# Two transformer layers with adaptive normalisation, four gated branches and SwiGLU

A Trainium2 kernel in Tile, and a series of changes to it. Each change is traced through the code, then its result is given.

The kernel runs two layers over 512 image and 256 context tokens: normalisation scaled by `mods`, pooling and attention branches merged by gates, `w_out`, a SwiGLU network in three parts and a final norm. A `Stream` runs generator jobs, and deferred callbacks and `ada` steps, which fill `mods`, are woven in between their yields. TensorE does most products as three matmuls on high and low halves (`mm3`); ScalarE and VectorE evacuate PSUM and do softmax and norm work, and the SP queue loads weights and `x`. Tiles share a few tags with fixed slot counts (`mm` 3, `sc` 2, `tr` 2, `pv` 1 in PSUM; one slot for each `x{k}`). Tile draws all semaphores from the order of accesses in the code, and a tag's slots are handed out in that same order.

## The inputs

The reference program's inputs, by name, type and shape:

~~~text
x: float32 [1, 512, 1024]
c: float32 [1, 1024]
ctx: float32 [1, 256, 1024]
c_ctx: float32 [1024]
ada_w: float32 [2, 1024, 6144]
ada_b: float32 [2, 6144]
norm1_g: float32 [2, 1024]
norm2_g: float32 [2, 1024]
w_in: float32 [2, 1024, 6048]
pool_w: float32 [2, 4, 64, 64]
pool_scale: float32 [2, 256]
na_rpb: float32 [2, 4, 15, 31]
swa_sink: float32 [2, 4]
mla_q_norm: float32 [2, 256]
mla_kv_norm: float32 [2, 128]
mla_w_uq: float32 [2, 256, 384]
mla_w_uk: float32 [2, 128, 4, 64]
mla_w_uv: float32 [2, 128, 4, 64]
w_branch: float32 [2, 4, 256, 1024]
w_out: float32 [2, 1024, 1024]
ffn_w1: float32 [2, 1024, 2816]
ffn_w3: float32 [2, 1024, 2816]
ffn_w2: float32 [2, 2816, 1024]
final_norm_g: float32 [1024]
~~~

## The kernel

This version passes the check below. Parts that the changes do not touch are left out, as marked.

~~~python
from collections import deque
from contextlib import ExitStack, nullcontext
import numpy as np
import concourse.bass as bass
import concourse.tile as tile
from concourse import mybir
from concourse.masks import make_identity
from concourse._compat import with_exitstack
F32 = mybir.dt.float32
F32R = mybir.dt.float32r
I32 = mybir.dt.int32
AF = mybir.ActivationFunctionType
ALU = mybir.AluOpType
AX = mybir.AxisListType
PSUM = bass.MemoryType.PSUM
DRAM = bass.MemoryType.DRAM
D = 1024
NX = 512
NC_ = 256
NT = NX + NC_
KD = D // 128
HID = 2816
NH = HID // 128
PARTS = (8, 7, 7)
GRID_W = 64
PADW = 47
MLA_SCALE = 96 ** -0.5
EPS = 1e-6
O_NA_K, O_NA_V, O_SWA_K, O_SWA_V, O_CKV, O_KR = 0, 256, 512, 640, 768, 896
O_NA_Q, O_SWA_Q, O_CQ, O_POOL, O_GATE = 928, 1184, 1440, 1696, 1952
PL = (0, NX)
PC = (NX, NT)
class Stream:
    def __init__(self):
        self.jobs, self.gen, self.job, self.late = deque(), None, None, []
# ... lines 36 to 39 left out
    def _load(self, job):
        if job["load"]:
            job["w"], job["load"] = job["load"](), None
    def defer(self, us, fn, key=None):
        self.late.append([us, fn, key])
    def need(self, *keys):
        while any(e[2] in keys for e in self.late):
            e = next(e for e in self.late if e[2] in keys)
            self.late.remove(e)
            e[1]()
    def flush(self):
        while self.late:
            self.late.pop(0)[1]()
    def step(self):
        if self.gen is None:
            if not self.jobs:
# ... lines 56 to 70 left out
        return us
    def until(self, job, late=True):
        while not job["done"]:
            self.step()
        if late:
            self.flush()
# ... lines 77 to 90 left out
def kernel_body(ctx: ExitStack, tc: tile.TileContext, a: dict, out: bass.AP):
    nc = tc.nc
    cp = ctx.enter_context(tc.tile_pool(name="cp", bufs=1))
    hp = ctx.enter_context(tc.tile_pool(name="hp", bufs=1))
    xp = ctx.enter_context(tc.tile_pool(name="xp", bufs=1))
    wp = ctx.enter_context(tc.tile_pool(name="wp", bufs=1))
    rp = ctx.enter_context(tc.tile_pool(name="rp", bufs=1))
    tp = ctx.enter_context(tc.tile_pool(name="tp", bufs=1))
    pp = ctx.enter_context(tc.tile_pool(name="pp", bufs=1, space=PSUM))
    dp = ctx.enter_context(tc.tile_pool(name="dp", bufs=1, space=DRAM))
    ctx.enter_context(tc.manual_schedule(engines={mybir.EngineType.SP}))
    RBUFS = {"q": 4, "k": 4, "v": 4, "y": 8, "c": 7}
    def big(tag, shape, dtype, name):
        return rp.tile(shape, dtype, tag=tag, name=name, bufs=RBUFS[tag])
    def tmp(shape, dtype, name):
        return tp.tile(shape, dtype, tag="t", name=name, bufs=7)
    def psum(tag, name, n=512):
        return pp.tile([128, 512], F32, tag=tag, name=name, bufs={"mm": 3, "sc": 2, "tr": 2, "pv": 1}[tag])[:, :n]
    def act_copy(o, i, scale=1.0):
        nc.scalar.activation(out=o, in_=i, func=AF.Copy, scale=scale)
    def sub_hi(o, i, hi):
        nc.vector.tensor_tensor(out=o, in0=i, in1=hi.bitcast(F32), op=ALU.subtract)
    def mm3(ps, ah, al, bh, bl, start, stop):
        nc.tensor.matmul(ps, ah, bh, start=start, stop=False)
        nc.tensor.matmul(ps, ah, bl, start=False, stop=False)
        return nc.tensor.matmul(ps, al, bh, start=False, stop=stop).ins
    def split_w(raw, shape, name, tiles=None):
        hi, lo = tiles or (wp.tile(shape, F32R, tag="w" + t, name=name + t, bufs=4) for t in ("hi", "lo"))
# ... lines 119 to 121 left out
    def load_w(src, shape, name, tiles=None):
        raw = wp.tile(shape, F32, tag="wraw", name=name + "r", bufs=3)
        nc.sync.dma_start(raw, src)
        return split_w(raw, shape, name, tiles)
    def slab(w, c0, name, r0=0, kn=KD, keep=None):
        out = []
        for k in range(0, kn, 4):
            n = min(4, kn - k)
            src = w[r0 + 128 * k:r0 + 128 * (k + n), c0:c0 + 128].rearrange("(k p) c -> p k c", p=128)
            tiles = [big(keep, [128, n, 128], F32R, name + t) for t in ("hi", "lo")] if keep else None
            out.append((*load_w(src, [128, n, 128], name, tiles), k, n))
        return out
    def block(src, shape, name):
        tiles = [wp.tile(shape, F32R, tag="wb" + t, name=name + t, bufs=2) for t in ("hi", "lo")]
        return load_w(src, shape, name, tiles)
    st = Stream()
    cur = {"ada": None, "cap": 6, "side": 0.0, "credit": 0.0, "groups": 0, "after": None, "lo": nc.gpsimd, "wants": (1.3, 2.0, 1.3, 1.4)}
    def mm_piece(ps, w, h, piece, step=4):
        kn = w[-1][2] + w[-1][3]
        s0, s1 = piece
        for hi, lo, k0, n in w:
            for j in range(n):
                hh, hl = h[k0 + j]
                cur["pe"] = mm3(ps, hi[:, j, :], lo[:, j, :], hh[:, s0:s1], hl[:, s0:s1], k0 + j == 0, k0 + j == kn - 1)
                if (j + 1) % step and j < n - 1:
                    continue
                cur["credit"] += cur["side"] * min(n, step) / 4
                while cur["credit"] >= 1:
                    cur["credit"] -= 1
                    if cur["groups"] + (cur["ada"] is not None) < cur["cap"]:
                        ada_run(1)
                yield min(n, step) * 3 * (s1 - s0) / 2400
    def together(ps, ws, piece):
        for us in zip(*(mm_piece(p, w, cur["h"], piece, 1) for p, w in zip(ps, ws))):
            yield sum(us)
    def feat_job(w, c0, name, pieces, post):
        def run(ws):
            for p in pieces:
                ps = psum("mm", "ps_" + name, p[1] - p[0])
                yield from mm_piece(ps, ws, cur["h"], p)
                post(ps, p)
        return st.add(run, lambda: slab(w, c0, name))
    ident = cp.tile([128, 128], F32, name="ident")
    make_identity(nc, ident)
    ones = cp.tile([128, 128], F32, name="ones")
    nc.vector.memset(ones, 1.0)
    quads = cp.tile([128, 128], F32, name="quads")
# ... lines 169 to 171 left out
    swm = cp.tile([128, 384], F32, name="swm")
    pedge = cp.tile([128, 2, 17], F32, name="pedge")
    sinkb = cp.tile([128, 2, 4], F32, name="sinkb")
    cols = cp.tile([128, 128], F32, name="cols")
    cols2 = cp.tile([128, 10], F32, name="cols2")
    mods = [cp.tile([128, 48, 2], F32, name=f"mod{l}") for l in range(2)]
    csp = cp.tile([128, KD, 4], F32R, name="csp")
    cs32 = cp.tile([128, KD, 2], F32, name="cs32")
    def c_ada(l, b):
        return cols[:, 48 * l + b:48 * l + b + 4]
# ... lines 182 to 184 left out
    def c_pool(l, i):
        return cols2[:, 2 * l + i:2 * l + i + 1]
# ... lines 187 to 189 left out
    def rows_of(src):
        return src.rearrange("l (r c) -> (l r) c", c=128)
# ... lines 192 to 220 left out
        def wide(v):
            return v.rearrange("p (b o) -> p b o", o=1).broadcast_to([128, 4, nj])
# ... lines 223 to 235 left out
    def ada_w(l, b0, k):
        return a["ada_w"][l][128 * k:128 * k + 128, 128 * b0:128 * b0 + 512]
    def ada_start():
# ... lines 239 to 241 left out
        def prepare(i):
# ... lines 243 to 248 left out
            w[i] = [rp.tile([128, 512], F32R, tag=t, name="ada" + t, bufs=3) for t in ("ph", "pl")]
# ... lines 250 to 257 left out
        for i, (b0, k) in enumerate(steps):
# ... lines 259 to 269 left out
            if k == KD - 1:
# ... lines 271 to 280 left out
                red = cp.tile([128, 4, 2], F32, tag="adared", name="adared", bufs=1)
# ... lines 282 to 284 left out
    def ada_rest():
        groups = [(0, b) for b in range(16, 48, 4)] + [(1, b) for b in range(0, 48, 4)]
        raws, loaded = {}, 0
        def load(n):
            nonlocal loaded
            while loaded < min(n, KD * len(groups)):
                (l, b0), k = groups[loaded // KD], loaded % KD
                raws[loaded] = rp.tile([128, 512], F32, tag=("p", "ph", "pl")[loaded // 3 % 3], name="adaraw", bufs=3)
# ... lines 293 to 302 left out
        for i in range(KD * len(groups)):
# ... lines 304 to 319 left out
            if k == KD - 1:
                part = cp.tile([128, 2, 16], F32, tag="adapart", name="adapart", bufs=1)
# ... lines 322 to 329 left out
    def ada_flush():
        if cur["ada"]:
            cur.pop("ada")()
            cur["ada"] = None
    def ada_all():
        yield from ada_start()
        yield from ada_rest()
    ada = ada_all()
    def ada_until(n):
        while cur["groups"] + (cur["ada"] is not None) < n:
            next(ada)
        ada_flush()
    def ada_run(n):
        for _ in range(n):
            if next(ada, 0) == 0:
                return
    def newton(src, n, mean, room=None):
        v, y, t = (cp.tile([128, 8], F32, tag=f"nw{c}", name=f"nw{c}", bufs=2)[:, :n] for c in "vyt")
        g = t
        if room is not None:
            y, g = room[:, 0:n], room[:, n:2 * n]
        V = nc.vector
        V.tensor_scalar(out=v, in0=src, scalar1=mean, scalar2=EPS, op0=ALU.mult, op1=ALU.add)
        V.tensor_scalar(out=g.bitcast(I32), in0=v.bitcast(I32), scalar1=1, scalar2=None, op0=ALU.logical_shift_right)
        V.tensor_scalar(out=y.bitcast(I32), in0=g.bitcast(I32), scalar1=-1, scalar2=0x5F3759DF, op0=ALU.mult, op1=ALU.add)
        for _ in range(3):
            V.scalar_tensor_tensor(out=t, in0=y, scalar=-0.5, in1=v, op0=ALU.mult, op1=ALU.mult)
            V.tensor_tensor(out=t, in0=t, in1=y, op=ALU.mult)
            V.scalar_tensor_tensor(out=y, in0=t, scalar=1.5, in1=y, op0=ALU.add, op1=ALU.mult)
        return y
    def newton_col(v):
        hv, y, t = (cp.tile([128, 1], F32, tag=f"nc{c}", name=f"nc{c}", bufs=2) for c in "vyt")
        V = nc.vector
        V.tensor_scalar(out=t.bitcast(I32), in0=v.bitcast(I32), scalar1=1, scalar2=None, op0=ALU.logical_shift_right)
        V.tensor_scalar(out=y.bitcast(I32), in0=t.bitcast(I32), scalar1=-1, scalar2=0x5F3759DF, op0=ALU.mult, op1=ALU.add)
        V.tensor_scalar(out=hv, in0=v, scalar1=-0.5, scalar2=None, op0=ALU.mult)
        for _ in range(3):
            V.tensor_scalar(out=t, in0=y, scalar1=y, scalar2=hv, op0=ALU.mult, op1=ALU.mult)
            V.tensor_scalar(out=y, in0=t, scalar1=1.5, scalar2=y, op0=ALU.add, op1=ALU.mult)
        return y
    def square_add(acc, src, first):
        if first:
            nc.scalar.activation(out=acc, in_=src, func=AF.Square)
        else:
            sq = tmp([128, src.shape[1]], F32, "nsq")
            nc.scalar.activation(out=sq, in_=src, func=AF.Square)
            nc.vector.tensor_tensor(out=acc, in0=acc, in1=sq, op=ALU.add)
    def rstd_diag(acc, n, mean, tag="tr"):
        nt = n // 128
        ps = psum(tag, "ps_ssq", 6 * nt)
        for t in range(nt):
            nc.tensor.matmul(ps[:, 2 * t:2 * t + 2], acc[:, 128 * t:128 * t + 128], ones[:, 0:2], start=True, stop=True)
        r = newton(ps[:, 0:2 * nt], 2 * nt, mean, ps[:, 2 * nt:6 * nt])
        dg = tmp([128, n], F32, "dg")
        for t in range(nt):
            i = nc.vector.tensor_scalar(out=dg[:, 128 * t:128 * t + 128], in0=ident, scalar1=r[:, 2 * t:2 * t + 1], scalar2=None, op0=ALU.mult)
        cur["last"] = i.ins
        return dg
    def rstd_rows(dg, n, tag="sc"):
        ps = psum(tag, "ps_rstd", n)
        nc.tensor.matmul(ps, ones, dg, start=True, stop=True)
        return ps
    class Norm:
        def __init__(self, l, which, n):
            self.b = (0, 8) if which == 1 else (24, 32)
            self.l = l
            self.acc = big("c", [128, n], F32, "acc")
            self.dg = {}
        def squares(self, m, piece):
            s0, s1 = piece
            square_add(self.acc[:, s0:s1], cur["x"][m][:, s0:s1], m == 0)
        def stats(self, piece):
            s0, s1 = piece
            self.dg[piece] = rstd_diag(self.acc[:, s0:s1], s1 - s0, 1.0 / D, "pv")
        def apply(self, piece):
            s0, s1 = piece
            n, cond = s1 - s0, 0 if s0 < NX else 1
            rstd = rstd_rows(self.dg[piece], n, "tr")
            for k in range(KD):
                sh, sc = (mods[self.l][:, b + k, cond:cond + 1] for b in self.b)
                t = psum("sc", "nh", n)
                nc.vector.scalar_tensor_tensor(out=t, in0=cur["x"][k][:, s0:s1], scalar=sc, in1=rstd, op0=ALU.mult, op1=ALU.mult)
                hh, hl = (t_[:, s0:s1] for t_ in cur["h"][k])
                nc.scalar.activation(out=hh, in_=t, func=AF.Identity, bias=sh)
                nc.vector.scalar_tensor_tensor(out=hl, in0=t, scalar=sh, in1=hh.bitcast(F32), op0=ALU.add, op1=ALU.subtract)
    def new_h(k0=0, k1=KD):
        return [(hp.tile([128, NT], F32R, name=f"hh{k}", tag=f"hh{k}"), hp.tile([128, NT], F32R, name=f"hl{k}", tag=f"hl{k}"))
                for k in range(k0, k1)]
    def new_x(name, n):
        return [xp.tile([128, n], F32, name=f"{name}{k}", tag=f"x{k}") for k in range(KD)]
# ... lines 420 to 422 left out
    def transposed(tiles, k, piece, name):
        s0, s1 = piece
        ps = psum("mm", name, s1 - s0)
        for t in range(s0 // 128, s1 // 128):
            nc.tensor.transpose(ps[:, 128 * t - s0:128 * t - s0 + 128], tiles[t][:, 128 * k:128 * k + 128], ident)
        return ps
# ... lines 429 to 440 left out
    for g in range(2):
        if g == 1:
            for k in range(3):
                raw = wp.tile([128, 416], F32, tag="wraw", name="tmr", bufs=3)
# ... lines 445 to 456 left out
    ssq = cp.tile([128, 12], F32, tag="ssq", name="ssq")
    ssum = cp.tile([128, 6], F32, tag="ssum", name="ssum")
# ... lines 459 to 504 left out
    for l in range(2):
# ... lines 506 to 509 left out
        TQ = NX if last else NT
        vst = dp.tile([NT, 384], F32, name=f"vst{l}")
        merged = [None] * KD
        mh = [None] * KD
        def pair(tag, n, name):
            return [big(tag, [128, n], F32R, name + t) for t in "hl"]
        kr = cp.tile([128, 6, 32], F32, name="kr", tag="kr")
        def tm_jobs():
            ps = []
            def load(k):
                if l == 0 and k < len(tm0):
                    raw = tm0[k]
                else:
                    raw = wp.tile([128, 416], F32, tag="wraw", name="tmr", bufs=3)
                    load_tm(raw, l, k)
                return split_w(raw, [128, 416], "tm")
            def run(k, w):
                if k == 0:
                    ps.extend(psum(("mm", "mm", "mm", "sc", "sc", "tr" if last else "pv")[t], "ps_tm", 416) for t in range(6))
                hh, hl = cur["h"][k]
                for t in range(6):
                    c = slice(128 * t, 128 * t + 128)
                    mm3(ps[t], hh[:, c], hl[:, c], w[0], w[1], k == 0, k == KD - 1)
                yield 18 * 416 / 2400
                if k == KD - 1:
                    for t in range(6):
                        v = tmp([128, 416], F32, "tmv")
                        act_copy(v, ps[t])
                        nc.vector.tensor_copy(kr[:, t, :], v[:, 384:416])
                        nc.scalar.dma_start(vst[128 * t:128 * t + 128, :], v[:, 0:384])
            return [st.add(lambda w, k=k: run(k, w), lambda k=k: load(k)) for k in range(KD)]
        def load_v(src_fn, wait, key):
# ... lines 542 to 549 left out
            def load():
                src_fn(raw.rearrange("p t h d -> p t (h d)"))
                st.defer(8.0, halves, key)
            st.defer(wait, load, key)
            return vs
        def na_v(pr, wait):
# ... lines 556 to 565 left out
        def pool_job(i, ys):
            y, w_ = [], []
            def weights():
                if not w_:
# ... lines 570 to 575 left out
                    w_.extend(cp.tile([128, 128], F32R, tag="pw" + t, name="pw" + t) for t in "hl")
# ... lines 577 to 629 left out
            def run(ws):
                ps = [psum("mm", "ps_pool") for _ in jobs]
                yield from together(ps, ws, PL)
                for p, (_, post) in zip(ps, jobs):
                    post(p, PL)
            return [st.add(run, lambda: [slab(w_in, c0, "pool", keep="y") for c0, _ in jobs])]
        def gate_job(i, y, m, before=None):
# ... lines 637 to 639 left out
            def run(w):
# ... lines 641 to 644 left out
                if i == 0:
                    merged[m] = xp.tile([128, TQ], F32, tag=f"x{m}", name="mg")
                if i == 3:
                    mh[m] = pair("qkvc"[m // 2], TQ, "mh")
                for s0, s1 in pieces:
# ... lines 650 to 655 left out
                    t = tmp([128, n], F32, "gt")
                    nc.scalar.activation(out=t, in_=pg, func=AF.Tanh, scale=0.5)
                    mg = merged[m][:, s0:s1]
                    if i == 0:
# ... lines 660 to 668 left out
        def stat(name):
            return cp.tile([128, 1], F32, tag=name, name=name, bufs=3)
        def p_tile():
            return rp.tile([128, NT], F32, tag="p", name="p", bufs=3)
        def neg(mx, scale=-1.0, other=None):
            nm = stat("nm")
            if other is None:
                nc.vector.tensor_scalar(out=nm, in0=mx, scalar1=scale, scalar2=None, op0=ALU.mult)
            else:
                nc.vector.tensor_scalar(out=nm, in0=mx, scalar1=other, scalar2=scale, op0=ALU.max, op1=ALU.mult)
            return nm
        def normalise(p, n, s):
            rs = stat("rs")
            nc.vector.reciprocal(rs, s)
            nc.vector.tensor_scalar(out=p[:, :n], in0=p[:, :n], scalar1=rs, scalar2=None, op0=ALU.mult)
        W_T0, W_T1, W_TR, W_PV = cur["wants"]
        def attend(heads):
            def turn(ps, ch, res):
# ... lines 687 to 692 left out
                for g0 in range(0, len(jobs), 4):
# ... lines 694 to 698 left out
                    ph, pl = (rp.tile([128, 512], F32R, tag=t, name=t, bufs=3)[:, :n] for t in ("ph", "pl"))
# ... lines 700 to 730 left out
        def two_heads(y, head_of, view):
            box = []
            def out(e, acc):
                if e == 0:
                    box.append(rp.tile([128, 256], F32, tag="yf", name="yf", bufs=2))
# ... lines 736 to 739 left out
                if e == 1:
                    dst, i = view(y[0], yf)
                    act_copy(dst, i)
                    sub_hi(view(y[1], yf)[0], i, dst)
            return [(*head_of(e), lambda acc, e=e: out(e, acc)) for e in range(2)]
        def nat_view(c0):
            return lambda t, f: (t[:, c0:c0 + 256], f)
# ... lines 747 to 752 left out
        FULL, LOW, HIGH = slice(0, 128), slice(0, 64), slice(64, 128)
        def ctx_att(score, v, e, sink=None, scale=1.0):
            def tile_p(i):
                s = psum("sc", "sc", 256)
                score(s, i)
                mx = stat("mx")
                nc.vector.tensor_reduce(out=mx, in_=s, axis=AX.X, op=ALU.max)
                nm = neg(mx, -scale, sink)
                p = p_tile()
                sm = stat("sm")
                nc.scalar.activation(out=p[:, :256], in_=s, func=AF.Exp, bias=nm, scale=scale, accum_out=sm)
                if sink is not None:
                    ex = stat("ex")
                    nc.scalar.activation(out=ex, in_=sink, func=AF.Exp, bias=nm)
                    nc.vector.tensor_scalar(out=sm, in0=sm, scalar1=ex, scalar2=None, op0=ALU.add)
                normalise(p, 256, sm)
                return p, None
            return ([lambda i=i: tile_p(i) for i in range(2)],
                    lambda ps: [(v[e][:, 4 + j, :], FULL, [(0, 128 * j), (1, 128 * j)]) for j in range(2)])
        def split_k(ps, piece, kd, kl, grid):
            s0, s1 = piece
            for e in range(2):
                r, o = slice(64 * e, 64 * e + 64), slice(64 - 64 * e, 128 - 64 * e)
                src, dst = ps[r], [t[r, s0:s1] for t in (kd[e], kl[e])]
                if grid and s0 == 0:
                    src = src.rearrange("p (r c) -> p c r", c=GRID_W)
                    dst = [t.rearrange("p (c r) -> p c r", r=8) for t in dst]
# ... lines 780 to 794 left out
        def new_k(n):
            return [big("k", [128, NT], F32R, "k") for _ in range(n)]
# ... lines 797 to 812 left out
        NA_BLK = ((0, 192, 0), (64, 256, 1), (192, 256, 1), (320, 192, 2))
# ... lines 814 to 826 left out
        def na_heads(pr, k, q, v, bias, y):
            kd, kl = k[0:2], k[2:4]
            def tile_p(e, b):
                st.need(f"bias{pr}")
                k0, nk, vv = NA_BLK[b]
                n = nk + NC_
                s = psum("sc", "sc")
                qk(s[:, :nk], q[e], 128 * b, kd[e], kl[e], k0, nk)
                qk(s[:, nk:n], q[e], 128 * b, kd[e], kl[e], NX, NC_)
                p = p_tile()
                m1, m2 = stat("mx"), stat("mx2")
                nc.vector.tensor_tensor_reduce(out=p[:, :nk], in0=s[:, :nk], in1=bias[e][:, vv].rearrange("p j r -> p (j r)")[:, :nk],
                                               scale=1.0, scalar=-3.0e38, op0=ALU.add, op1=ALU.max, accum_out=m1)
                nc.vector.tensor_reduce(out=m2, in_=s[:, nk:n], axis=AX.X, op=ALU.max)
                nm = neg(m1, -1.0, m2)
                s1, s2 = stat("sm"), stat("sm2")
                nc.scalar.activation(out=p[:, nk:n], in_=s[:, nk:n], func=AF.Exp, bias=nm, accum_out=s2)
                nc.scalar.activation(out=p[:, :nk], in_=p[:, :nk], func=AF.Exp, bias=nm, accum_out=s1)
                nc.vector.tensor_scalar(out=s1, in0=s1, scalar1=s2, scalar2=None, op0=ALU.add)
                normalise(p, n, s1)
                return p, None
            def vt(e, i):
                st.need(f"nav{pr}")
                return v[e][:, i, :]
            def of(e, half):
                def chunks(ps):
                    if half == 0:
                        return [(vt(e, 4), FULL, [(0, 192), (1, 256)]), (vt(e, 5), FULL, [(0, 320), (1, 384)]),
                                (vt(e, 0), FULL, [(0, 64), (1, 0)]), (vt(e, 1), FULL, [(1, 128)]), (vt(e, 3), LOW, [(0, 0)])]
                    return [(vt(e, 4), FULL, [(0, 256), (1, 192)]), (vt(e, 5), FULL, [(0, 384), (1, 320)]),
                            (vt(e, 2), FULL, [(0, 128), (1, 0)]), (vt(e, 1), FULL, [(0, 0)]), (vt(e, 3), HIGH, [(1, 64)])]
                return [lambda b=b: tile_p(e, b) for b in (2 * half, 2 * half + 1)], chunks
# ... lines 859 to 864 left out
        def rope_job(c0, name, pieces_, tab, post):
            def rotate(ps, piece):
# ... lines 867 to 872 left out
                nc.vector.tensor_tensor(out=f, in0=ps, in1=tab[0], op=ALU.mult)
                def rest():
                    nc.vector.tensor_tensor(out=t, in0=t, in1=tab[1], op=ALU.mult)
                    nc.vector.tensor_tensor(out=f, in0=f, in1=t, op=ALU.add)
# ... lines 877 to 893 left out
        def swa_heads(g, kd, kl, q, v, y):
            def tile_p(e, b):
                sink = sinkb[:, l, 2 * g + e:2 * g + e + 1]
                b0, b1 = max(b - 1, 0), min(b + 1, 3)
                nk = 128 * (b1 - b0 + 1)
                n = nk + NC_
                sl, sx = psum("sc", "sc", nk), psum("sc", "sc", NC_)
                qk(sl, q[e], 128 * b, kd, kl, 128 * b0, nk)
                qk(sx, q[e], 128 * b, kd, kl, NX, NC_)
                p = p_tile()
                m1, m2 = stat("mx"), stat("mx2")
                m0 = 0 if b else 128
                nc.vector.tensor_tensor_reduce(out=p[:, :nk], in0=sl, in1=swm[:, m0:m0 + nk], scale=1.0, scalar=-3.0e38,
                                               op0=ALU.add, op1=ALU.max, accum_out=m1)
                nc.vector.tensor_reduce(out=m2, in_=sx, axis=AX.X, op=ALU.max)
                nc.vector.tensor_scalar(out=m1, in0=m1, scalar1=sink, scalar2=m2, op0=ALU.max, op1=ALU.max)
                nm = neg(m1)
                s1, s2, ex = stat("sm"), stat("sm2"), stat("ex")
                nc.scalar.activation(out=p[:, nk:n], in_=sx, func=AF.Exp, bias=nm, accum_out=s2)
                nc.scalar.activation(out=p[:, :nk], in_=p[:, :nk], func=AF.Exp, bias=nm, accum_out=s1)
                nc.scalar.activation(out=ex, in_=sink, func=AF.Exp, bias=nm)
                nc.vector.tensor_scalar(out=s1, in0=s1, scalar1=s2, scalar2=ex, op0=ALU.add, op1=ALU.add)
                normalise(p, n, s1)
                return p, {**{j: 128 * (j - b0) for j in range(b0, b1 + 1)}, 4: nk, 5: nk + 128}
            def of(e, half):
                def chunks(ps):
                    order = (4, 5, 0, 1, 2) if half == 0 else (4, 5, 2, 3, 1)
                    st.need("swv")
                    return [(v[g][:, j, :], FULL, [(i, c[j]) for i, (_, c) in enumerate(ps) if j in c]) for j in order]
                return [lambda b=b: tile_p(e, b) for b in (2 * half, 2 * half + 1)], chunks
            heads = []
            for half in range(2):
                heads += two_heads(y, lambda e: of(e, half), nat_view(256 * half))
            if not last:
                heads += two_heads(y, lambda e: ctx_att(lambda ps, i: qk(ps, q[e], NX + 128 * i, kd, kl, NX, NC_), v, g,
                                                        sinkb[:, l, 2 * g + e:2 * g + e + 1]), nat_view(NX))
            return heads
        def slab_uq(pr):
            raw = wp.tile([128, 2, 2, 96], F32, tag="wraw", name="uqr", bufs=3)
            nc.sync.dma_start(raw.rearrange("p k h c -> p k (h c)"),
                              a["mla_w_uq"][l][:, 192 * pr:192 * pr + 192].rearrange("(k p) c -> p k c", p=128))
            wh, wl = (wp.tile([128, 2, 2, 128], F32R, name="wq" + t, tag="w" + t, bufs=4) for t in ("hi", "lo"))
# ... lines 936 to 953 left out
            def run(_):
                kt.extend([new_k(2), new_k(2)])
                for s0, s1 in (PL, PC):
                    ps = psum("sc", "ps_kr", s1 - s0)
                    for i in range(s0 // 128, s1 // 128):
                        nc.tensor.transpose(ps[0:32, 128 * i - s0:128 * i - s0 + 128], kr[:, i, :], ident)
                    act_copy(kt[0][0][64:96, s0:s1], ps[0:32])
                    sub_hi(kt[0][1][64:96, s0:s1], ps[0:32], kt[0][0][64:96, s0:s1])
                    for c in range(2):
                        nc.gpsimd.tensor_copy(kt[1][c][64:96, s0:s1], kt[0][c][64:96, s0:s1].bitcast(F32))
                    yield (s1 - s0) / 1200
            return st.add(run)
        def rms_jobs(c0, dst, pieces_, name):
            box, acc_ = [], {}
            def keep(i, ps, piece):
# ... lines 969 to 981 left out
                def stats():
                    dg = rstd_diag(acc, n, 1.0 / (128 * len(box)))
                    def rest():
                        rstd = rstd_rows(dg, n)
                        for j, b in enumerate(box):
                            hi, lo = (t[:, s0:s1] for t in b)
                            f = tmp([128, n], F32, "cf")
                            nc.vector.tensor_tensor(out=f, in0=hi.bitcast(F32), in1=lo.bitcast(F32), op=ALU.add)
                            nc.vector.scalar_tensor_tensor(out=f, in0=f, scalar=c_rms(l, len(box), j), in1=rstd, op0=ALU.mult, op1=ALU.mult)
                            act_copy(hi, f)
                            sub_hi(lo, f, hi)
                    st.defer(2.5, rest)
# ... lines 994 to 998 left out
            def run(wq):
                for e in range(2):
                    q = new_q()
                    qs.append(q)
                    for s0, s1 in pieces:
                        n = s1 - s0
                        ps = psum("tr", "ps_uq", n)
                        for k in range(2):
                            mm3(ps, wq[0][:, k, e, :], wq[1][:, k, e, :], cq[k][0][:, s0:s1], cq[k][1][:, s0:s1], k == 0, k == 1)
                        src = ps[0:96]
                        if s0 == 0:
                            f, t = tmp([128, 512], F32, "qf"), tmp([128, 512], F32, "qt")
                            nc.vector.tensor_tensor(out=f[0:96], in0=ps[0:96], in1=tab[0:96], op=ALU.mult)
                            nc.vector.tensor_tensor(out=t[64:96], in0=ps[96:128], in1=tab[96:128], op=ALU.mult)
                            nc.vector.tensor_tensor(out=f[64:96], in0=f[64:96], in1=t[64:96], op=ALU.add)
                            src = f[0:96]
                        act_copy(q[0][0:96, s0:s1], src)
                        sub_hi(q[1][0:96, s0:s1], src, q[0][0:96, s0:s1])
                        yield 6 * n / 2400
            return st.add(run, lambda: slab_uq(pr)), qs
        def mla_k_job(pr, ck, kt):
            def run(wk):
                for s0, s1 in (PL, PC):
                    ps = psum("mm", "ps_uk", s1 - s0)
                    mm3(ps, wk[0], wk[1], ck[0][:, s0:s1], ck[1][:, s0:s1], True, True)
                    for e in range(2):
                        r = slice(64 * e, 64 * e + 64)
                        act_copy(kt[e][0][0:64, s0:s1], ps[r])
                        sub_hi(kt[e][1][0:64, s0:s1], ps[r], kt[e][0][0:64, s0:s1])
                    yield 3 * (s1 - s0) / 2400
            return st.add(run, lambda: load_w(a["mla_w_uk"][l].rearrange("c h d -> c (h d)")[:, 128 * pr:128 * pr + 128], [128, 128], "uk"))
        def mla_v_job(ck, vs):
            def run(wv):
                vs.extend(big("v", [128, 6, 128], F32R, "v") for _ in range(4))
                for t0 in range(0, 6, 2):
                    ps = psum("sc", "ps_uv").rearrange("p (t c) -> p t c", t=2)
                    for t in range(2):
                        c = slice(128 * (t0 + t), 128 * (t0 + t) + 128)
                        mm3(ps[:, t, :], ck[0][:, c], ck[1][:, c], wv[0], wv[1], True, True)
                    for e in range(4):
                        act_copy(vs[e][:, t0:t0 + 2, 0:64], ps[:, :, 64 * e:64 * e + 64])
                    for e in range(4):
                        sub_hi(vs[e][:, t0:t0 + 2, 64:128], ps[:, :, 64 * e:64 * e + 64], vs[e][:, t0:t0 + 2, 0:64])
                    yield 6 * 256 / 2400
            return st.add(run, lambda: load_w(a["mla_w_uv"][l].rearrange("c h d -> c (h d)"), [128, 256], "uv"))
        def mla_heads(qs, kt, v, y):
# ... lines 1045 to 1047 left out
            def tile_p(e, b):
                sl, sx = psum("sc", "sc"), psum("sc", "sc", NC_)
                qk3(sl, e, 128 * b, 0, NX)
                qk3(sx, e, 128 * b, NX, NC_)
                m1, m2 = stat("mx"), stat("mx2")
                nc.vector.tensor_reduce(out=m1, in_=sl, axis=AX.X, op=ALU.max)
                nc.vector.tensor_reduce(out=m2, in_=sx, axis=AX.X, op=ALU.max)
                nm = neg(m1, -MLA_SCALE, m2)
                s1, s2 = stat("sm"), stat("sm2")
                p = p_tile()
                nc.scalar.activation(out=p[:, :NX], in_=sl, func=AF.Exp, bias=nm, scale=MLA_SCALE, accum_out=s1)
                nc.scalar.activation(out=p[:, NX:NT], in_=sx, func=AF.Exp, bias=nm, scale=MLA_SCALE, accum_out=s2)
                nc.vector.tensor_scalar(out=s1, in0=s1, scalar1=s2, scalar2=None, op0=ALU.add)
                normalise(p, NT, s1)
                return p, None
            def of(e, half):
                return ([lambda b=b: tile_p(e, b) for b in (2 * half, 2 * half + 1)],
                        lambda ps: [(v[e][:, j, :], FULL, [(0, 128 * j), (1, 128 * j)]) for j in (4, 5, 0, 1, 2, 3)])
            heads = []
            for half in range(2):
                heads += two_heads(y, lambda e: of(e, half), nat_view(256 * half))
            if not last:
                heads += two_heads(y, lambda e: ctx_att(lambda ps, i: qk3(ps, e, NX + 128 * i, NX, NC_), v, e, None, MLA_SCALE), nat_view(NX))
            return heads
        def mix():
# ... lines 1073 to 1159 left out
        def load_x(j):
            xq[j] = [big("c", [128, 3, 256], F32, "xq") for _ in range(2)]
            c = slice(256 * j, 256 * j + 256)
            tok = lambda n, t0, t1: a[n][0, 128 * t0:128 * t1, c].rearrange("(t p) c -> p t c", p=128)
            nc.sync.dma_start(xq[j][0], tok("x", 0, 3))
            nc.sync.dma_start(xq[j][1][:, 0:1, :], tok("x", 3, 4))
            nc.sync.dma_start(xq[j][1][:, 1:3, :], tok("ctx", 0, 2))
        def turn_x(m):
            if m == 0:
                cur["x"] = []
            x = xp.tile([128, TQ], F32, name="x", tag=f"x{m}")
            cur["x"].append(x)
            if last:
                nc.sync.dma_start(x, xst[m])
                return
            for s0, s1 in (PL, PC):
                ps = psum("mm", "ps_xt", s1 - s0)
                for t in range(s0 // 128, s1 // 128):
                    nc.tensor.transpose(ps[:, 128 * t - s0:128 * t - s0 + 128],
                                        xq[m // 2][t // 3][:, t % 3, 128 * (m % 2):128 * (m % 2) + 128], ident)
                act_copy(x[:, s0:s1], ps)
        def before(m):
            if m == 1 and not last:
                cur["side"] = 1.4
            if m > last:
                turn_x(m - 1 - last)
            if not last and m % 2 == 1 and m < 7:
                load_x(m // 2 + 1)
        def side_on(_):
            if not last:
                load_x(0)
            return
            yield
        st.add(side_on)
        for m in range(KD):
            gate_job(3, y_mla, m, before)
        def side_one(_):
            if last:
                turn_x(KD - 2)
                st.defer(6.0, lambda: turn_x(KD - 1), "x")
            else:
                turn_x(KD - 1)
            if not last:
                ada_until(2)
            return
            yield
        st.add(side_one)
        def project_jobs(w, name, h_, b, new_norm, first, rest, r0=0, kn=KD):
            kept = {}
            nm = {}
            def add_x(ps, m, p):
                s0, s1 = p
                c = 0 if s0 < NX else 1
                x = cur["x"][m][:, s0:s1]
                nc.vector.scalar_tensor_tensor(out=x, in0=ps, scalar=mods[l][:, b + m, c:c + 1], in1=x, op0=ALU.mult, op1=ALU.add)
                if new_norm:
                    if not nm:
                        nm[0] = new_norm()
                    st.defer(1.5, lambda: nm[0].squares(m, p), p)
            def go(m, w_, ps_, tag="mm"):
                for p in ps_:
                    ps = psum("mm" if p == first else tag, "ps_" + name, p[1] - p[0])
                    yield from mm_piece(ps, w_, h_, p)
                    add_x(ps, m, p)
            def run(m, w_):
                late = new_norm and rest and m >= 4
                if late:
                    kept[m] = w_
                if b == 16 and m == 3:
                    st.need("x")
                if not last and b == 16 and m == KD - 1:
                    ada_until(6)
                    cur["side"] = 0.0
                elif new_norm and b == 40 and m == 0:
                    ada_run(1000)
                    cur["side"] = 0.0
                yield from go(m, w_, (first,) if late else (first, *rest), "tr" if b == 16 else "mm")
                if late and m == KD - 1:
                    st.defer(2.0, stats)
                    st.defer(5.5, apply, "norm")
            def stats():
                st.need(first)
                nm[0].stats(first)
            def apply():
                cur["h"] = new_h()
                nm[0].apply(first)
            def tail(m):
                yield from go(m, kept[m], rest)
                if m == KD - 1:
                    st.need("norm")
            for m in range(KD):
                keep = "y" if new_norm and rest and m in (4, 5) else None
                j = st.add(lambda w_, m=m: run(m, w_), lambda m=m, keep=keep: slab(w, 128 * m, name, r0, kn, keep))
            if new_norm and rest:
# ... lines 1254 to 1257 left out
        def swiglu(g, p1, p3, p):
            s0, s1 = p
            t = tmp([128, s1 - s0], F32, "ft")
            nc.scalar.activation(out=t, in_=p1, func=AF.Tanh, scale=0.5)
            nc.vector.scalar_tensor_tensor(out=t, in0=t, scalar=1.0, in1=p1, op0=ALU.add, op1=ALU.mult)
            nc.vector.tensor_tensor(out=t, in0=t, in1=p3, op=ALU.mult)
            act_copy(g[0][:, s0:s1], t)
            sub_hi(g[1][:, s0:s1], t, g[0][:, s0:s1])
        def first_ffn_jobs(g):
            held = {}
            def first(w):
                held[0] = w
                g.append(pair("q", TQ, "g"))
# ... lines 1271 to 1276 left out
            def stats():
                st.need(split[1])
                nm2[0].stats(split[1])
            def one(i, q, w=None):
                if w:
                    held[1 + i] = w
                if i == 0 and q == 0:
                    g.append(pair("q", TQ, "g"))
                held["ps", i] = psum("mm", "ps_w13", split[q][1] - split[q][0])
                yield from mm_piece(held["ps", i], held[1 + i], cur["h"], split[q])
                if i:
                    swiglu(g[1], held["ps", 0], held["ps", 1], split[q])
                    if q == 0:
                        cur["side"], cur["cap"] = 0.0 if last else 0.75, 99
                        cur["after"] = cur["last"]
            def second(_):
                ps = [psum("mm", "ps_w13", split[1][1] - split[1][0]) for _ in range(2)]
                yield from together(ps, held[0], split[1])
                swiglu(g[0], *ps, split[1])
            st.add(first, lambda: [slab(a[n][l], 0, "w13", keep="y") for n in ("ffn_w1", "ffn_w3")])
            for i, n in enumerate(("ffn_w1", "ffn_w3")):
                st.add(lambda w, i=i: one(i, 0, w), lambda n=n: slab(a[n][l], 128, "w13"))
# ... lines 1299 to 1333 left out
            def run(_):
                if i == 0:
                    gate_rows()
                for q in range(8 * i // n, 8 * (i + 1) // n):
                    turn_back(q % 4, q // 4)
                    yield 0.5
            st.add(run)
        def final_jobs(g, r0, n):
            late, acc = [], []
            def load(j, k, tiles=None):
                raw = wp.tile([128, 512], F32, tag="wraw", name="w2tr", bufs=3)
# ... lines 1345 to 1351 left out
            def add_x(t, j):
                x = xtok[t][j]
                p = tmp([128, 512], F32, "fp")
                parts = ((0, 256), (256, 512)) if t == 3 and j else ((0, 512),)
                for i, (c0, c1) in enumerate(parts):
                    c = slice(c0, c1)
                    nc.vector.tensor_tensor(out=x[:, c], in0=acc[t][:, c], in1=x[:, c], op=ALU.add)
                    o = 8 if i else 2 * t + j
                    nc.scalar.activation(out=p[:, c], in_=x[:, c], func=AF.Square, accum_out=ssq[:, o:o + 1])
                if len(parts) > 1:
                    nc.vector.tensor_tensor(out=ssq[:, 7:8], in0=ssq[:, 7:8], in1=ssq[:, 8:9], op=ALU.add)
                nc.gpsimd.tensor_tensor(out=x, in0=x, in1=rows["f"][j], op=ALU.mult)
            def run0(k, w):
                cur["lo"] = nc.vector
                late.append(load(1, k, [hp.tile([128, 512], F32R, name="w2t", tag=f"h{c}{k}") for c in "hl"]))
# ... lines 1367 to 1391 left out
            ssq = cp.tile([128, 12], F32, tag="ssq", name="ssq")
# ... lines 1393 to 1397 left out
        for part in PARTS:
            g = []
            end = hc0 + part == NH
            for j in range(part):
                if hc0 + j == 0:
                    first_ffn_jobs(g)
                elif hc0 + j > 1:
                    ffn_jobs(128 * (hc0 + j), g, j)
                if end and last:
                    turn_back_job(j, part)
            if end and last:
                final_jobs(g, 128 * hc0, part)
                break
            make = (lambda: Norm(1, 1, NT)) if end else None
            j, nm = project_jobs(a["ffn_w2"][l], "w2", g, 40, make, PL, pieces[1:], 128 * hc0, part)
            hc0 += part
        if last:
            break
        st.until(j)
        norm = nm[0]
        xst = dp.tile([KD, 128, NX], F32, name="xst")
        for k in range(KD):
            nc.scalar.dma_start(xst[k], cur["x"][k][:, 0:NX])
    st.drain()
_INS = ["x", "c", "ctx", "c_ctx", "ada_w", "ada_b", "norm1_g", "norm2_g", "w_in", "pool_w", "pool_scale", "na_rpb", "swa_sink",
        "mla_q_norm", "mla_kv_norm", "mla_w_uq", "mla_w_uk", "mla_w_uv", "w_branch", "w_out", "ffn_w1", "ffn_w3", "ffn_w2",
        "final_norm_g"]
_OUTS = [((1, 512, 1024), "float32")]
# ... lines 1426 to 1469 left out
def kernel(**inputs):
# ... lines 1471 to 1478 left out
    for name, arr in arrays.items():
        args[name] = nc.dram_tensor(f"in_{name}_dram", arr.shape, mybir.dt.from_np(arr.dtype), kind="ExternalInput").ap()
    outs = []
    for i, (shape, dtype) in enumerate(_OUTS):
        outs.append(nc.dram_tensor(f"out_{i}_dram", shape, mybir.dt.from_np(np.dtype(dtype)), kind="ExternalOutput").ap())
# ... lines 1484 to 1488 left out
~~~

## The check

Each version is built for the chip and then run in the instruction-level simulator with its race detector on. The run must end, and the outputs must be finite and agree with the reference within bounds. A version can fail by a data race (a PSUM bank conflict among them), a semaphore race, a deadlock, NaN or inf, wrong values, a read of memory that it has not written, or a refusal by the build. The simulator fills memory that was never written with NaN and refuses most reads of bytes that still belong to an earlier tile. Tile gives a tile its slot at its first write; tiles of one tag take their slots in the order in which the code first writes them, while other ready work may be reordered; a deadlock over slots is found when the kernel is built.

## Change 1, to the kernel above

~~~diff
--- before.py
+++ after.py
@@ -670,12 +670,9 @@
             return cp.tile([128, 1], F32, tag=name, name=name, bufs=3)
         def p_tile():
             return rp.tile([128, NT], F32, tag="p", name="p", bufs=3)
-        def neg(mx, scale=-1.0, other=None):
+        def neg(mx, scale=-1.0):
             nm = stat("nm")
-            if other is None:
-                nc.vector.tensor_scalar(out=nm, in0=mx, scalar1=scale, scalar2=None, op0=ALU.mult)
-            else:
-                nc.vector.tensor_scalar(out=nm, in0=mx, scalar1=other, scalar2=scale, op0=ALU.max, op1=ALU.mult)
+            nc.vector.tensor_scalar(out=nm, in0=mx, scalar1=scale, scalar2=None, op0=ALU.mult)
             return nm
         def normalise(p, n, s):
             rs = stat("rs")
@@ -757,14 +754,16 @@
                 score(s, i)
                 mx = stat("mx")
                 nc.vector.tensor_reduce(out=mx, in_=s, axis=AX.X, op=ALU.max)
-                nm = neg(mx, -scale, sink)
+                if sink is not None:
+                    nc.vector.tensor_tensor(out=mx, in0=mx, in1=sink, op=ALU.max)
+                nm = neg(mx, -scale)
                 p = p_tile()
                 sm = stat("sm")
                 nc.scalar.activation(out=p[:, :256], in_=s, func=AF.Exp, bias=nm, scale=scale, accum_out=sm)
                 if sink is not None:
                     ex = stat("ex")
                     nc.scalar.activation(out=ex, in_=sink, func=AF.Exp, bias=nm)
-                    nc.vector.tensor_scalar(out=sm, in0=sm, scalar1=ex, scalar2=None, op0=ALU.add)
+                    nc.vector.tensor_tensor(out=sm, in0=sm, in1=ex, op=ALU.add)
                 normalise(p, 256, sm)
                 return p, None
             return ([lambda i=i: tile_p(i) for i in range(2)],
@@ -838,7 +837,8 @@
                 nc.vector.tensor_tensor_reduce(out=p[:, :nk], in0=s[:, :nk], in1=bias[e][:, vv].rearrange("p j r -> p (j r)")[:, :nk],
                                                scale=1.0, scalar=-3.0e38, op0=ALU.add, op1=ALU.max, accum_out=m1)
                 nc.vector.tensor_reduce(out=m2, in_=s[:, nk:n], axis=AX.X, op=ALU.max)
-                nm = neg(m1, -1.0, m2)
+                nc.vector.tensor_tensor(out=m1, in0=m1, in1=m2, op=ALU.max)
+                nm = neg(m1)
                 s1, s2 = stat("sm"), stat("sm2")
                 nc.scalar.activation(out=p[:, nk:n], in_=s[:, nk:n], func=AF.Exp, bias=nm, accum_out=s2)
                 nc.scalar.activation(out=p[:, :nk], in_=p[:, :nk], func=AF.Exp, bias=nm, accum_out=s1)
@@ -912,7 +912,7 @@
                 nc.scalar.activation(out=p[:, nk:n], in_=sx, func=AF.Exp, bias=nm, accum_out=s2)
                 nc.scalar.activation(out=p[:, :nk], in_=p[:, :nk], func=AF.Exp, bias=nm, accum_out=s1)
                 nc.scalar.activation(out=ex, in_=sink, func=AF.Exp, bias=nm)
-                nc.vector.tensor_scalar(out=s1, in0=s1, scalar1=s2, scalar2=ex, op0=ALU.add, op1=ALU.add)
+                nc.vector.scalar_tensor_tensor(out=s1, in0=s1, scalar=s2, in1=ex, op0=ALU.add, op1=ALU.add)
                 normalise(p, n, s1)
                 return p, {**{j: 128 * (j - b0) for j in range(b0, b1 + 1)}, 4: nk, 5: nk + 128}
             def of(e, half):
@@ -1052,7 +1052,8 @@
                 m1, m2 = stat("mx"), stat("mx2")
                 nc.vector.tensor_reduce(out=m1, in_=sl, axis=AX.X, op=ALU.max)
                 nc.vector.tensor_reduce(out=m2, in_=sx, axis=AX.X, op=ALU.max)
-                nm = neg(m1, -MLA_SCALE, m2)
+                nc.vector.tensor_tensor(out=m1, in0=m1, in1=m2, op=ALU.max)
+                nm = neg(m1, -MLA_SCALE)
                 s1, s2 = stat("sm"), stat("sm2")
                 p = p_tile()
                 nc.scalar.activation(out=p[:, :NX], in_=sl, func=AF.Exp, bias=nm, scale=MLA_SCALE, accum_out=s1)
@@ -1225,15 +1226,13 @@
                 late = new_norm and rest and m >= 4
                 if late:
                     kept[m] = w_
-                if b == 16 and m == 3:
-                    st.need("x")
                 if not last and b == 16 and m == KD - 1:
                     ada_until(6)
                     cur["side"] = 0.0
                 elif new_norm and b == 40 and m == 0:
                     ada_run(1000)
                     cur["side"] = 0.0
-                yield from go(m, w_, (first,) if late else (first, *rest), "tr" if b == 16 else "mm")
+                yield from go(m, w_, (first,) if late else (first, *rest))
                 if late and m == KD - 1:
                     st.defer(2.0, stats)
                     st.defer(5.5, apply, "norm")
~~~

The change rewrites several of the attention maxima and sums with tensor-tensor forms, drops `neg`'s `other` argument and, in `project_jobs`, removes `st.need("x")` and the `"tr"` tag choice. Two things are to be checked: whether `cur["x"]` holds each tile before `add_x` indexes it, and whether the three `mm` slots serve both pieces of every `w_out` job without a circular wait.

In layer 0, `before` calls `turn_x` for 0 to 6 and `side_one` for 7, all ahead of the `w_out` jobs. In the last layer `before` supplies 0 to 5, `side_one` supplies 6, and tile 7 is queued by `st.defer(6.0, lambda: turn_x(KD - 1), "x")`. `add_x` with m = 7 is the first to index that tile. Jobs 0 to 3 each cover all 512 columns and yield 8 * 3 * 512 / 2400 = 5.12, so 20.48 µs pass before m = 4. The keyless `st.defer(2.0, stats)`, whose result `apply` reads, shows that entries run on elapsed time alone. Tile 7 is therefore appended well before its index is used.

`go` takes one tile, `mm_piece` fills it, and `add_x` reads it before the loop takes the next. Both pieces on `mm` thus keep one of three slots open at a time, and `ps_xt` is copied out inside `turn_x`.

The rewritten maxima and sums compute the same values on `[128, 1]` operands that all start at partition 0.

Verdict: it passes the check.

Result: the version passed the check.

## Change 2, on top of change 1

~~~diff
--- before.py
+++ after.py
@@ -145,7 +145,7 @@
                 cur["pe"] = mm3(ps, hi[:, j, :], lo[:, j, :], hh[:, s0:s1], hl[:, s0:s1], k0 + j == 0, k0 + j == kn - 1)
                 if (j + 1) % step and j < n - 1:
                     continue
-                cur["credit"] += cur["side"] * min(n, step) / 4
+                cur["credit"] += cur["side"]
                 while cur["credit"] >= 1:
                     cur["credit"] -= 1
                     if cur["groups"] + (cur["ada"] is not None) < cur["cap"]:
@@ -374,12 +374,12 @@
             sq = tmp([128, src.shape[1]], F32, "nsq")
             nc.scalar.activation(out=sq, in_=src, func=AF.Square)
             nc.vector.tensor_tensor(out=acc, in0=acc, in1=sq, op=ALU.add)
-    def rstd_diag(acc, n, mean, tag="tr"):
+    def rstd_diag(acc, n, mean):
         nt = n // 128
-        ps = psum(tag, "ps_ssq", 6 * nt)
+        ps = psum("tr", "ps_ssq", 2 * nt)
         for t in range(nt):
             nc.tensor.matmul(ps[:, 2 * t:2 * t + 2], acc[:, 128 * t:128 * t + 128], ones[:, 0:2], start=True, stop=True)
-        r = newton(ps[:, 0:2 * nt], 2 * nt, mean, ps[:, 2 * nt:6 * nt])
+        r = newton(ps, 2 * nt, mean)
         dg = tmp([128, n], F32, "dg")
         for t in range(nt):
             i = nc.vector.tensor_scalar(out=dg[:, 128 * t:128 * t + 128], in0=ident, scalar1=r[:, 2 * t:2 * t + 1], scalar2=None, op0=ALU.mult)
@@ -400,7 +400,7 @@
             square_add(self.acc[:, s0:s1], cur["x"][m][:, s0:s1], m == 0)
         def stats(self, piece):
             s0, s1 = piece
-            self.dg[piece] = rstd_diag(self.acc[:, s0:s1], s1 - s0, 1.0 / D, "pv")
+            self.dg[piece] = rstd_diag(self.acc[:, s0:s1], s1 - s0, 1.0 / D)
         def apply(self, piece):
             s0, s1 = piece
             n, cond = s1 - s0, 0 if s0 < NX else 1
@@ -842,7 +842,7 @@
                 s1, s2 = stat("sm"), stat("sm2")
                 nc.scalar.activation(out=p[:, nk:n], in_=s[:, nk:n], func=AF.Exp, bias=nm, accum_out=s2)
                 nc.scalar.activation(out=p[:, :nk], in_=p[:, :nk], func=AF.Exp, bias=nm, accum_out=s1)
-                nc.vector.tensor_scalar(out=s1, in0=s1, scalar1=s2, scalar2=None, op0=ALU.add)
+                nc.vector.tensor_tensor(out=s1, in0=s1, in1=s2, op=ALU.add)
                 normalise(p, n, s1)
                 return p, None
             def vt(e, i):
@@ -906,7 +906,7 @@
                 nc.vector.tensor_tensor_reduce(out=p[:, :nk], in0=sl, in1=swm[:, m0:m0 + nk], scale=1.0, scalar=-3.0e38,
                                                op0=ALU.add, op1=ALU.max, accum_out=m1)
                 nc.vector.tensor_reduce(out=m2, in_=sx, axis=AX.X, op=ALU.max)
-                nc.vector.tensor_scalar(out=m1, in0=m1, scalar1=sink, scalar2=m2, op0=ALU.max, op1=ALU.max)
+                nc.vector.scalar_tensor_tensor(out=m1, in0=m1, scalar=sink, in1=m2, op0=ALU.max, op1=ALU.max)
                 nm = neg(m1)
                 s1, s2, ex = stat("sm"), stat("sm2"), stat("ex")
                 nc.scalar.activation(out=p[:, nk:n], in_=sx, func=AF.Exp, bias=nm, accum_out=s2)
@@ -1058,7 +1058,7 @@
                 p = p_tile()
                 nc.scalar.activation(out=p[:, :NX], in_=sl, func=AF.Exp, bias=nm, scale=MLA_SCALE, accum_out=s1)
                 nc.scalar.activation(out=p[:, NX:NT], in_=sx, func=AF.Exp, bias=nm, scale=MLA_SCALE, accum_out=s2)
-                nc.vector.tensor_scalar(out=s1, in0=s1, scalar1=s2, scalar2=None, op0=ALU.add)
+                nc.vector.tensor_tensor(out=s1, in0=s1, in1=s2, op=ALU.add)
                 normalise(p, NT, s1)
                 return p, None
             def of(e, half):
@@ -1182,8 +1182,8 @@
         def before(m):
             if m == 1 and not last:
                 cur["side"] = 1.4
-            if m > last:
-                turn_x(m - 1 - last)
+            if m:
+                turn_x(m - 1)
             if not last and m % 2 == 1 and m < 7:
                 load_x(m // 2 + 1)
         def side_on(_):
@@ -1195,11 +1195,7 @@
         for m in range(KD):
             gate_job(3, y_mla, m, before)
         def side_one(_):
-            if last:
-                turn_x(KD - 2)
-                st.defer(6.0, lambda: turn_x(KD - 1), "x")
-            else:
-                turn_x(KD - 1)
+            turn_x(KD - 1)
             if not last:
                 ada_until(2)
             return
@@ -1217,9 +1213,9 @@
                     if not nm:
                         nm[0] = new_norm()
                     st.defer(1.5, lambda: nm[0].squares(m, p), p)
-            def go(m, w_, ps_, tag="mm"):
+            def go(m, w_, ps_):
                 for p in ps_:
-                    ps = psum("mm" if p == first else tag, "ps_" + name, p[1] - p[0])
+                    ps = psum("tr" if b == 16 and p != first else "mm", "ps_" + name, p[1] - p[0])
                     yield from mm_piece(ps, w_, h_, p)
                     add_x(ps, m, p)
             def run(m, w_):
~~~

The change adds `cur["side"]` whole at each credit point, keeps `newton`'s work in SBUF, moves all `ps_ssq` tiles to tag `tr`, and calls `turn_x` one gate earlier in the last layer. Two things are to be checked: whether the two `tr` slots serve `ps_ssq`, `ps_rstd` and second-piece tiles without a circular wait, and whether `turn_x` runs exactly once per `m`, in order.

`ps_ssq` is filled by `nt` matmuls and read by the first `tensor_scalar` of `newton`; with `room` unset, nothing touches it later. `ps_rstd` is opened and read eight times inside one `apply` call. Neither function yields, so each tile is closed in code order before any other code runs. A second-piece tile from `go` does stay open across the yields of `mm_piece`, and `stats` or `apply` can fall there: that makes one plus one, against `"tr": 2`. In the last layer the sixth `ps_tm` also holds one `tr` slot, again leaving one.

`before` now calls `turn_x(m - 1)` for m = 1 to 7, giving 0 to 6, and `side_one` adds `turn_x(KD - 1)`. That is eight calls in ascending order in both layers, with `cur["x"]` reset at m = 0; layer 0 already turned tile m - 1 in at gate m, so the last layer reuses the slots of `merged` at the same spacing.

`min(n, step) / 4` never exceeds 1, so the whole credit only brings `ada` steps earlier. `cap`, `ada_until(2)`, `ada_until(6)` and `ada_run(1000)` still bound them.

Verdict: it passes the check.

Result: the version passed the check.

## Change 3, on top of change 2

~~~diff
--- before.py
+++ after.py
@@ -1282,7 +1282,7 @@
                 if i:
                     swiglu(g[1], held["ps", 0], held["ps", 1], split[q])
                     if q == 0:
-                        cur["side"], cur["cap"] = 0.0 if last else 0.75, 99
+                        cur["side"] = 0.0 if last else 0.75
                         cur["after"] = cur["last"]
             def second(_):
                 ps = [psum("mm", "ps_w13", split[1][1] - split[1][0]) for _ in range(2)]
@@ -1410,6 +1410,8 @@
             break
         st.until(j)
         norm = nm[0]
+        ada_run(1000)
+        cur["side"] = 0.0
         xst = dp.tile([KD, 128, NX], F32, name="xst")
         for k in range(KD):
             nc.scalar.dma_start(xst[k], cur["x"][k][:, 0:NX])
~~~

The change stops `one` from setting `cur["cap"]` to 99 and adds `ada_run(1000)` and a zero `side` after `st.until(j)`. Two things are to be checked: whether `mods[0]` columns 40 to 47 are written before `add_x` of the first `w2` project reads them, and whether `mods[1]` columns 0 to 15 are written before `Norm.apply` reads them.

`ada_rest` works through groups of four columns, starting with `(0, b) for b in range(16, 48, 4)`: six groups give columns 16 to 39, and groups seven and eight give 40 to 47. `ada_until(6)` in the last `w_out` job stops at six. After that `mm_piece` calls `ada_run(1)` only under `cur["groups"] + (cur["ada"] is not None) < cur["cap"]`. `cap` starts at 6 and the removed assignment was what raised it, so 6 < 6 fails at every credit, whatever `side` holds.

The first `w2` project belongs to `part` 8, where `hc0 + part` is 8 and not `NH` = 22, so `make` is `None`. The branch `elif new_norm and b == 40 and m == 0:` is skipped, and `add_x` issues a read of `mods[l][:, b + m, c:c + 1]` with b = 40 on columns that no earlier instruction wrote.

`mods[1]` columns 0 to 15 do precede their reader, through `ada_run(1000)` in the third project. That call and the one after `st.until(j)` both follow the first project's reads of unwritten memory.

Verdict: it reads memory that it has not written, or goes out of bounds.

Result: the version read memory that it had not written, or went out of bounds.

~~~text
RuntimeError: Attempt to read data for sbuf tensor mod0_97 (id: 14) accessed memory that's uninitialized
~~~

## Change 4, to the kernel above

~~~diff
--- before.py
+++ after.py
@@ -1057,7 +1057,7 @@
                 p = p_tile()
                 nc.scalar.activation(out=p[:, :NX], in_=sl, func=AF.Exp, bias=nm, scale=MLA_SCALE, accum_out=s1)
                 nc.scalar.activation(out=p[:, NX:NT], in_=sx, func=AF.Exp, bias=nm, scale=MLA_SCALE, accum_out=s2)
-                nc.vector.tensor_scalar(out=s1, in0=s1, scalar1=s2, scalar2=None, op0=ALU.add)
+                nc.vector.tensor_tensor(out=s1, in0=s1, in1=s2, op=ALU.add)
                 normalise(p, NT, s1)
                 return p, None
             def of(e, half):
@@ -1181,8 +1181,8 @@
         def before(m):
             if m == 1 and not last:
                 cur["side"] = 1.4
-            if m > last:
-                turn_x(m - 1 - last)
+            if m:
+                turn_x(m - 1)
             if not last and m % 2 == 1 and m < 7:
                 load_x(m // 2 + 1)
         def side_on(_):
~~~

The change adds `s2` to `s1` with `tensor_tensor` in `mla_heads` and makes `before` call `turn_x(m - 1)` for every nonzero `m` in both layers. Two things are to be checked: whether `before` and `side_one` together call `turn_x` exactly once per `m`, so that `cur["x"][m]` is tile `m`, and whether `merged[m - 1]` has had its last read when `turn_x` takes its slot.

In the last layer `before` now calls `turn_x(m - 1)` for m = 1 to 7, giving 0 to 6. `side_one` still takes its `if last:` arm: `turn_x(KD - 2)` is 6 again, then 7 is deferred. `cur["x"]` receives nine entries, and both index 6 and index 7 are tiles of tag `x6`, in a pool with `bufs=1`.

Layer 0 already turns tile m - 1 in at gate m in the passing kernel, so by the same spacing the second place holds.

The repeated tile does not. Its first write, `nc.sync.dma_start(x, xst[m])`, waits for the earlier `x6` to be released. `Norm.apply` reads that earlier tile as `cur["x"][6]` beside `rstd`. `rstd` comes from `self.acc`, to which `squares` adds `cur["x"][7]`, the repeated tile, not yet written. One slot, two live tiles: each waits for the other.

The shifted index would also give m = 7 the data of `xst[6]`, but the build stops first on the slot.

Verdict: it deadlocks.

Result: the version deadlocked.

~~~text
DeadlockException: Deadlock detected!
Tile x_19297 (needed by I-19298, InstDMACopy from kernel.py::1173) is waiting for a slot of tag 'x6' of pool 'xp' (bufs=1); all of that tag's slots are held by x_19243.
If the tiles on a line above must be live at the same time, raise bufs= for their tag or give some of them another tag.
  line 1484, in kernel: with tile.TileContext(nc) as tc:
~~~

## Change 5, on top of change 2

~~~diff
--- before.py
+++ after.py
@@ -374,12 +374,12 @@
             sq = tmp([128, src.shape[1]], F32, "nsq")
             nc.scalar.activation(out=sq, in_=src, func=AF.Square)
             nc.vector.tensor_tensor(out=acc, in0=acc, in1=sq, op=ALU.add)
-    def rstd_diag(acc, n, mean):
+    def rstd_diag(acc, n, mean, tag="tr"):
         nt = n // 128
-        ps = psum("tr", "ps_ssq", 2 * nt)
+        ps = psum(tag, "ps_ssq", 6 * nt)
         for t in range(nt):
             nc.tensor.matmul(ps[:, 2 * t:2 * t + 2], acc[:, 128 * t:128 * t + 128], ones[:, 0:2], start=True, stop=True)
-        r = newton(ps, 2 * nt, mean)
+        r = newton(ps[:, 0:2 * nt], 2 * nt, mean, ps[:, 2 * nt:6 * nt])
         dg = tmp([128, n], F32, "dg")
         for t in range(nt):
             i = nc.vector.tensor_scalar(out=dg[:, 128 * t:128 * t + 128], in0=ident, scalar1=r[:, 2 * t:2 * t + 1], scalar2=None, op0=ALU.mult)
@@ -400,7 +400,7 @@
             square_add(self.acc[:, s0:s1], cur["x"][m][:, s0:s1], m == 0)
         def stats(self, piece):
             s0, s1 = piece
-            self.dg[piece] = rstd_diag(self.acc[:, s0:s1], s1 - s0, 1.0 / D)
+            self.dg[piece] = rstd_diag(self.acc[:, s0:s1], s1 - s0, 1.0 / D, "pv")
         def apply(self, piece):
             s0, s1 = piece
             n, cond = s1 - s0, 0 if s0 < NX else 1
~~~

The change widens `ps_ssq` to `6 * nt` columns, passes the upper part to `newton` as `room`, and takes the tile from tag `pv` in `Norm.stats`. Two things are to be checked: whether the single `pv` slot is free of any other open tile whenever `stats` writes `ps_ssq`, and whether `newton`'s `y` and `g` columns stay apart from `src` and live until `dg` is built.

In the printed lines tag `pv` is taken by the sixth `ps_tm` of layer 0 and by `Norm.stats`. `ps_tm` is open from k = 0 to k = 7, but at k = 0 the loop over six `t` already reads all 768 columns of `cur["h"][k]`. Any `stats` call behind that `h` therefore stands earlier in the code. In the last layer that tile is on `tr`. The `stats` calls of `project_jobs` and `first_ffn_jobs` come after `w_out` products, whose `mh` inputs need every finished attention output. Inside `rstd_diag` there is no yield, so the slot is taken and given back within one call.

For n = 512, `nt` is 4: `src` is columns 0 to 7, `y` 8 to 15 and `g` 16 to 23 of 512. The writes to `y` and `g` are 4-byte and follow the matmuls, and no matmul enters this tile afterwards. Each two-tensor step pairs `y` in PSUM with `v` or `t` in SBUF, within the one PSUM tensor input that the Trainium skill's PSUM page allows VectorE. `dg` reads `r` from the same tile, which holds the slot until that read.

Verdict: it passes the check.

Result: the version passed the check.

## Change 6, on top of change 2

~~~diff
--- before.py
+++ after.py
@@ -376,10 +376,10 @@
             nc.vector.tensor_tensor(out=acc, in0=acc, in1=sq, op=ALU.add)
     def rstd_diag(acc, n, mean):
         nt = n // 128
-        ps = psum("tr", "ps_ssq", 2 * nt)
+        ps = psum("tr", "ps_ssq", 6 * nt)
         for t in range(nt):
             nc.tensor.matmul(ps[:, 2 * t:2 * t + 2], acc[:, 128 * t:128 * t + 128], ones[:, 0:2], start=True, stop=True)
-        r = newton(ps, 2 * nt, mean)
+        r = newton(ps[:, 0:2 * nt], 2 * nt, mean, ps[:, 2 * nt:6 * nt])
         dg = tmp([128, n], F32, "dg")
         for t in range(nt):
             i = nc.vector.tensor_scalar(out=dg[:, 128 * t:128 * t + 128], in0=ident, scalar1=r[:, 2 * t:2 * t + 1], scalar2=None, op0=ALU.mult)
@@ -1282,7 +1282,7 @@
                 if i:
                     swiglu(g[1], held["ps", 0], held["ps", 1], split[q])
                     if q == 0:
-                        cur["side"], cur["cap"] = 0.0 if last else 0.75, 99
+                        cur["side"] = 0.0 if last else 0.75
                         cur["after"] = cur["last"]
             def second(_):
                 ps = [psum("mm", "ps_w13", split[1][1] - split[1][0]) for _ in range(2)]
~~~

The change passes the upper columns of a wider `tr` tile to `newton` as `room` and stops `one` from setting `cur["cap"]` to 99. Two things are to be checked: whether `mods[0]` columns 40 to 47 are written before `add_x` of the first `w2` project reads them, and whether `newton`'s `y` and `g` columns in `ps_ssq` stay apart from `src` and live until `dg` is built.

`add_x` of a `w2` project reads `mods[l][:, b + m, c:c + 1]` with b = 40, so columns 40 to 47. `ada_rest` writes four columns per group from 16 upwards; the first six groups end at column 39, and `ada_until(6)` in the last `w_out` job stops there. Further steps need `cur["groups"] + (cur["ada"] is not None) < cur["cap"]`, and with `cap` left at its initial 6 the comparison is 6 < 6. `side` = 0.75 still builds credit, but each credit is spent without a call to `ada_run(1)`.

In layer 0 the first project has `part` 8, so `end` is false and `make` is `None`. The only other trigger in `run`, `elif new_norm and b == 40 and m == 0:`, is false until the third project. The first project's `add_x` therefore reads columns that nothing has written.

The second place is in order: at n = 512 `src`, `y` and `g` take columns 0 to 7, 8 to 15 and 16 to 23, and the `tr` slot is held until `dg` has read `r`. It does not help the unwritten `mods[0]` columns.

Verdict: it reads memory that it has not written, or goes out of bounds.

Result: the version read memory that it had not written, or went out of bounds.

~~~text
RuntimeError: Attempt to read data for sbuf tensor mod0_97 (id: 14) accessed memory that's uninitialized
~~~
